# A change to a kernel

A Trainium2 kernel in raw Bass. Each change is traced through the code before it is run; then its result is given, and at the end why.

## The inputs

From the reference program:

~~~python
D_MODEL = 1024
BATCH = 1
SEQ = 1024
DEPTH = 2
CTX_LEN = 256
GRID_W = 64
F32 = jnp.float32
GLA_HEADS = 4
GLA_DK = 64
GLA_DV = 64
GLA_GATE_RANK = 16
GLA_GATE_NORM = 16.0
GLA_CHUNK = 64
DIFF_HEADS = 4
DIFF_DH = 32
DIFF_DV = 2 * DIFF_DH
SWA_HEADS = 8
SWA_KV_HEADS = 2
SWA_Q_PER_KV = SWA_HEADS // SWA_KV_HEADS
SWA_DH = 64
WINDOW = 128
BLOCK = 128
ROPE_BASE = 10000.0
GLA_QK_W = GLA_HEADS * GLA_DK
GLA_V_W = GLA_HEADS * GLA_DV
DIFF_QK_W = DIFF_HEADS * 2 * DIFF_DH
DIFF_V_W = DIFF_HEADS * DIFF_DV
SWA_Q_W = SWA_HEADS * SWA_DH
SWA_KV_W = SWA_KV_HEADS * SWA_DH
IN_SPLITS = (GLA_QK_W, GLA_QK_W, GLA_V_W, GLA_V_W, GLA_GATE_RANK, GLA_GATE_RANK,
             DIFF_QK_W, DIFF_QK_W, DIFF_V_W, SWA_Q_W, SWA_KV_W, SWA_KV_W)
IN_WIDTH = 2 * GLA_QK_W + 2 * GLA_V_W + 2 * GLA_GATE_RANK + 2 * DIFF_QK_W + DIFF_V_W + SWA_Q_W + 2 * SWA_KV_W
MIX_WIDTH = GLA_V_W + DIFF_V_W + SWA_Q_W
FFN_HIDDEN = ((8 * D_MODEL // 3 + 255) // 256) * 256
def setup_inputs(seed: int = 0) -> dict:
    key = jax.random.key(seed)
    ks = jax.random.split(key, 20)
    D = D_MODEL
    def nrm(k, shape, s):
        return jax.random.normal(k, shape, F32) * s
    return {
        'x': nrm(ks[0], (BATCH, SEQ, D), 1.0),
        'c': nrm(ks[1], (BATCH, D), 1.0),
        'ctx': nrm(ks[2], (BATCH, CTX_LEN, D), 1.0),
        'c_ctx': nrm(ks[3], (D,), 1.0),
        'w_ada': nrm(ks[4], (DEPTH, D, 6 * D), 0.5 * D ** -0.5),
        'b_ada': nrm(ks[5], (DEPTH, 6 * D), 0.02),
        'w_in': nrm(ks[6], (DEPTH, D, IN_WIDTH), D ** -0.5),
        'w_gla_gate': nrm(ks[7], (DEPTH, 2, GLA_GATE_RANK, GLA_QK_W), GLA_GATE_RANK ** -0.5),
        'b_gla_gate': nrm(ks[8], (DEPTH, 2, GLA_QK_W), 0.1),
        'gla_norm_g': 1.0 + nrm(ks[9], (DEPTH, GLA_DV), 0.02),
        'diff_lambda': nrm(ks[10], (DEPTH, 4, DIFF_DH), 0.1),
        'diff_norm_g': 1.0 + nrm(ks[11], (DEPTH, DIFF_DV), 0.02),
        'swa_sink': nrm(ks[12], (DEPTH, SWA_HEADS), 0.5),
        'w_out': nrm(ks[13], (DEPTH, MIX_WIDTH, D), MIX_WIDTH ** -0.5 * DN_BETA),
        'ln_g': 1.0 + nrm(ks[14], (DEPTH, 2, D), 0.02),
        'ln_b': nrm(ks[15], (DEPTH, 2, D), 0.02),
        'w_ffn_gate': nrm(ks[16], (DEPTH, D, FFN_HIDDEN), D ** -0.5),
        'w_ffn_up': nrm(ks[17], (DEPTH, D, FFN_HIDDEN), D ** -0.5),
        'w_ffn_down': nrm(ks[18], (DEPTH, FFN_HIDDEN, D), FFN_HIDDEN ** -0.5 * DN_BETA),
    }
def setup_inputs(seed=0):
    import zlib
    import numpy as np
    out = dict(_drawn_inputs(seed))
    spreads = {}
    factors = {'ctx': 5.035,
     'b_ada': 4.993,
     'w_gla_gate': 7.588,
     'b_gla_gate': 8.0,
     'gla_norm_g': 51.24,
     'diff_lambda': 8.0,
     'diff_norm_g': 44.266,
     'swa_sink': 200.0}
    for name, (base, spread) in spreads.items():
        noise = np.random.default_rng([zlib.crc32(name.encode()), seed]).standard_normal(out[name].shape)
        drawn = base * np.exp(spread * noise) if base else spread * noise
        out[name] = __import__('jax').numpy.asarray(drawn.astype(out[name].dtype))
    for name, factor in factors.items():
        out[name] = (out[name] * factor).astype(out[name].dtype)
    return out
~~~

## The kernel

This version passes the check below. Parts that the changes do not touch are left out, as marked.

~~~python
import math
from contextlib import ExitStack
import concourse.bass as bass
import concourse.mybir as mybir
F32 = mybir.dt.float32
F32R = mybir.dt.float32r
I32 = mybir.dt.int32
ALU = mybir.AluOpType
ACT = mybir.ActivationFunctionType
AX = mybir.AxisListType
P = 128
LAYERS = 2
D = 1024
KT = D // P
N_CTX, N_LAT = 256, 1024
T = N_CTX + N_LAT
# ... lines 17 to 60 left out
class Live:
    def __init__(self, r, units, before):
        self.r, self.units, self.before = r, units, before
        self.starts = before == 0
    def __call__(self, lag):
        return self.r - lag < self.units and (self.before is None or self.r - lag >= -self.before)
# ... lines 67 to 77 left out
def allocators(nc, ctx, phase):
    def sb(name, shape, dt=F32):
        return ctx.enter_context(nc.sbuf_tensor(name, shape, dt))
    def ps(name, shape):
        return ctx.enter_context(nc.psum_tensor(name, shape, F32))
# ... lines 83 to 108 left out
def first_norm(nc, t, res):
    with nc.cleanup_on_exit(), ExitStack() as ctx:
        sb, ps, sem = allocators(nc, ctx, "first_")
        uhi, ulo, ident, silu_c, weights = res["uhi"], res["ulo"], res["ident"], res["silu_c"], res["in_weights"]
# ... lines 113 to 139 left out
        normed, turned, u_done, hi_done, lo_pool, lo_dve = (
            sem("normed"), sem("turned"), sem("u_done"), sem("hi_done"), sem("lo_pool"), sem("lo_dve"))
# ... lines 142 to 146 left out
        def columns(u):
            tiles = GROUPS[units[u][0]]
            return slice(tiles[0] * P, (tiles[-1] + 1) * P)
        def parts(u):
            return slice(2 * units[u][1], 2 * units[u][1] + 2)
# ... lines 152 to 157 left out
        def _(sp):
# ... lines 159 to 161 left out
            def load_chunk(c):
                if c >= WR:
                    sp.wait_ge(product_done, c - WR + 1)
                cols = slice(c * BANK, (c + 1) * BANK)
                for j in range(4):
                    part = slice(c * BANK + j * P, c * BANK + (j + 1) * P)
# ... lines 168 to 181 left out
        def _(pool):
# ... lines 183 to 191 left out
            for u in range(len(units)):
                if not low_by_dve(u):
                    pool.wait_ge(hi_done, u + 1)
                    pool.tensor_tensor(ulo[:, parts(u), columns(u)], modulated(u), uhi[:, parts(u), columns(u)].bitcast(F32), ALU.subtract).then_inc(lo_pool, 1)
        @block.tensor
        def _(pe):
# ... lines 198 to 210 left out
            def turn(u):
                g, kp = units[u]
                pe.wait_ge(normed, GROUPS[g][-1] + 1)
                if u >= TURNS:
                    pe.wait_ge(u_done, u - TURNS + 1)
# ... lines 216 to 229 left out
        def _(act):
# ... lines 231 to 233 left out
            def normalize(i):
                act.wait_ge(nm_done, i + 1)
                act.activation(h[:, i, :], h[:, i, :], ACT.Identity, scale=rstd[:, i:i + 1], bias=nmu[:, i:i + 1]).then_inc(normed, 1)
            def deviation(i):
                act.wait_ge(mv_done, i + 1)
                act.activation(sd[:, i:i + 1], mv[:, i, 1:2], ACT.Sqrt, bias=eps[:, 0:1]).then_inc(sd_done, 1)
            for i in range(TILES):
                deviation(i)
                if i:
                    normalize(i - 1)
                if i == 2:
                    act.wait_ge(weights["raw_in"][0], 16)
                    act.copy(weights["whi"][:, 0, :, :], weights["raw"][:, 0, :].rearrange("p (k n) -> p k n", k=KT)).then_inc(weights["w_hi"], 1)
            normalize(TILES - 1)
            act.wait_ge(mods_done, MOD_CHUNKS)
            for u in range(len(units)):
# ... lines 250 to 258 left out
                m.then_inc(u_done, 1)
        @block.vector
        def _(dve):
# ... lines 262 to 267 left out
            def normalizers(i):
                dve.wait_ge(sd_done, i + 1)
                dve.reciprocal(rstd[:, i:i + 1], sd[:, i:i + 1]).then_inc(rs_done, 1)
                dve.wait_ge(rs_done, i + 1)
                dve.scalar_tensor_tensor(nmu[:, i:i + 1], mv[:, i, 0:1], -1.0, rstd[:, i:i + 1], ALU.mult, ALU.mult).then_inc(nm_done, 1)
# ... lines 273 to 277 left out
            def norms(tiles):
                for i in tiles:
                    statistics(i)
                    if i > tiles[0]:
                        normalizers(i - 1)
                normalizers(tiles[-1])
# ... lines 284 to 288 left out
            for u in range(len(units)):
                dve.wait_ge(u_done, u + 1)
                dve.tensor_copy(uhi[:, parts(u), columns(u)], modulated(u)).then_inc(hi_done, 1)
                if low_by_dve(u):
                    dve.wait_ge(hi_done, u + 1)
                    dve.tensor_tensor(ulo[:, parts(u), columns(u)], modulated(u), uhi[:, parts(u), columns(u)].bitcast(F32), ALU.subtract).then_inc(lo_dve, 1)
def norm_tiles(nc, t, res, kind, layer, tiles, last):
    with nc.cleanup_on_exit(), ExitStack() as ctx:
# ... lines 297 to 300 left out
        modulated = not last
# ... lines 302 to 310 left out
        uhi, ulo, ident = res["uhi"], res["ulo"], res["ident"]
# ... lines 312 to 325 left out
        if attn:
# ... lines 327 to 331 left out
            Y = ps(nm + "y", [P, 2, D])
# ... lines 333 to 358 left out
        turned, u_done, u_hi, u_lo = sem("turned"), sem("u_done"), sem("u_hi"), sem("u_lo")
# ... lines 360 to 382 left out
        def dst_rows(i, u):
            if last:
# ... lines 385 to 447 left out
        def _(pe):
            def step(i, r, live):
                if attn and live(PROD):
# ... lines 451 to 455 left out
                    for k, half in order:
                        if first:
                            pe.wait_ge(wo_lo, k + 1)
                        cols = slice(half * BANK, (half + 1) * BANK)
                        mm = product(pe, Y[:, s, cols], mhi[:, s, k, :], mlo[:, s, k, :],
# ... lines 461 to 470 left out
                if live(NEXT) and not late(i, r - NEXT):
# ... lines 472 to 474 left out
                    wait_count(pe, u_done, count(i, u) - 2)
# ... lines 476 to 481 left out
        def _(dve):
# ... lines 483 to 500 left out
            def normalizers(i, u, j):
                s = u % 2
                inverse(i, u, j)
                dve.scalar_tensor_tensor(nmu[:, s, j:j + 1], mv[:, s, j, 0:1], -1.0, rstd[:, s, j:j + 1], ALU.mult, ALU.mult).then_inc(nm_done[j], 1)
            def step(i, r, live):
                if post and live(NEXT) and not late(i, r - NEXT):
                    normalizers(i, r - NEXT, 1)
                if post and live(SUM):
# ... lines 509 to 512 left out
                    if attn:
                        dve.wait_ge(y_done, count(i, u))
                        y = Y[:, s, :]
# ... lines 516 to 535 left out
                if not post and live(SPLIT):
                    u, s = r - SPLIT, (r - SPLIT) % 2
                    dve.wait_ge(u_done, count(i, u))
                    dve.tensor_copy(uhi[:, :, bass.ds(i * 2 * P + u * P, P)], x[:, s, :].rearrange("p (k n) -> p k n", k=KT)).then_inc(u_hi, 1)
                if not post and live(NEXT):
                    normalizers(i, r - NEXT, 1)
# ... lines 542 to 550 left out
        def _(act):
            act.wait_ge(eps_set, 1)
            if attn:
                act.wait_ge(mix_in, 16)
                act.copy(mhi[:, 0, :, :], mix[:, 0, :, :]).then_inc(mix_hi, 1)
                for k in range(KT):
                    act.wait_ge(wo_in[k % NS], 16 * (k // NS + 1))
                    act.copy(wohi[:, k, :], staging[k % NS]).then_inc(wo_hi, 1)
# ... lines 559 to 561 left out
            def deviation(i, u, j):
                s = u % 2
                act.wait_ge(mv_done[j], count(i, u))
                act.activation(sd[:, s, j:j + 1], mv[:, s, j, 1:2], ACT.Sqrt, bias=eps[:, 0:1]).then_inc(sd_done[j], 1)
            def normalize(i, u):
                s = u % 2
                act.wait_ge(nm_done[1], count(i, u))
                wait_count(act, u_lo, count(i, u) - 2)
                act.activation(x[:, s, :], h[:, s, :], ACT.Identity, scale=rstd[:, s, 1:2], bias=nmu[:, s, 1:2]).then_inc(normed[1], 1)
            def step(i, r, live):
                if post and live(NEXT) and not late(i, r - NEXT):
                    normalize(i, r - NEXT)
                if attn and live(0) and not first_tile(i, r):
# ... lines 575 to 577 left out
                    act.copy(mhi[:, s, :, :], mix[:, 0, :, :]).then_inc(mix_hi, 1)
                if live(SPLIT) and not late(i, r - SPLIT):
# ... lines 580 to 584 left out
                    m.then_inc(u_done, 1)
                if post and live(SUM) and not late(i, r - SUM):
                    deviation(i, r - SUM, 0)
                if post and live(SPLIT) and not late(i, r - SPLIT):
                    u, s = r - SPLIT, (r - SPLIT) % 2
                    act.wait_ge(u_done, count(i, u))
                    act.copy(uhi[:, :, bass.ds(i * 2 * P + u * P, P)], x[:, s, :].rearrange("p (k n) -> p k n", k=KT)).then_inc(u_hi, 1)
                if post and live(SUM) and not late(i, r - SUM):
                    deviation(i, r - SUM, 1)
                if not post and live(NEXT):
                    deviation(i, r - NEXT, 1)
                    normalize(i, r - NEXT)
            stagger(act, step)
        @block.gpsimd
        def _(pool):
# ... lines 600 to 611 left out
            def step(i, r, live):
# ... lines 613 to 616 left out
                if modulated and live(SPLIT) and not late(i, r - SPLIT):
                    u, s = r - SPLIT, (r - SPLIT) % 2
                    at = bass.ds(i * 2 * P + u * P, P)
                    pool.wait_ge(u_hi, count(i, u))
                    pool.tensor_tensor(ulo[:, :, at], x[:, s, :].rearrange("p (k n) -> p k n", k=KT), uhi[:, :, at].bitcast(F32), ALU.subtract).then_inc(u_lo, 1)
            stagger(pool, step)
def input_projection(nc, t, res, layer, begun, loaded):
    with nc.cleanup_on_exit(), ExitStack() as ctx:
        sb, ps, sem = allocators(nc, ctx, f"in{layer}_")
        nm = f"in{layer}_"
        uhi, ulo, ident = res["uhi"], res["ulo"], res["ident"]
# ... lines 628 to 694 left out
        def _(sp):
# ... lines 696 to 708 left out
            def pass_ranks():
# ... lines 710 to 713 left out
                for base in (0, 64):
                    rows = slice(GATE_RANK, 2 * GATE_RANK)
# ... lines 716 to 725 left out
            def store_heads(n):
                m = ropes(n)
                sp.wait_ge(out_lo, m + 1)
                rows = slice((IN_ORDER[n] - PLAIN_TILES) * P, (IN_ORDER[n] - PLAIN_TILES + 1) * P)
# ... lines 730 to 751 left out
        def _(pool):
# ... lines 753 to 762 left out
            def split(n):
                s = n % 2
                pool.wait_ge(w_hi, n + 1)
                pool.tensor_tensor(wlo[:, s, :, :], raw[:, s, :].rearrange("p (k n) -> p k n", k=KT),
                                   whi[:, s, :, :].bitcast(F32), ALU.subtract).then_inc(w_ready, 1)
# ... lines 768 to 770 left out
            split(1)
            split_values("A")
            split(2)
            split_values("B")
            for n in range(3, IN_TILES):
                split(n)
            pool.wait_ge(pad_out, 48)
        @block.tensor
        def _(pe):
            def take_bank(u, c):
                k = earlier_in_bank(u, c)
                if k is not None:
                    pe.wait_ge(evacuated, k + 1)
                return acc[:, bank(u, c), :]
            def tile(n):
                s = n % 2
                pe.wait_ge(*split_done(n))
                for c, (t0, tn) in enumerate(chunks_of(n)):
                    out = take_bank(n, c)
                    for k in range(KT):
                        mm = product(pe, out[:, 0:tn], whi[:, s, k, :], wlo[:, s, k, :],
                                     uhi[:, k, t0:t0 + tn], ulo[:, k, t0:t0 + tn], k == 0, k == KT - 1)
# ... lines 793 to 799 left out
            def values(g):
                w = VALUES[g]
                pe.wait_ge(v_ready[g], 1)
                for c, (t0, tn) in enumerate(chunks_of(g)):
                    out = take_bank(g, c)
                    for k in range(KT):
                        cols = slice(k * w, (k + 1) * w)
                        mm = product(pe, out[:, 0:w], uhi[:, k, t0:t0 + tn], ulo[:, k, t0:t0 + tn],
# ... lines 808 to 813 left out
            def gate_logits(j):
# ... lines 815 to 821 left out
                for half in range(2):
                    rows = slice(64 * half, 64 * half + 33)
# ... lines 824 to 834 left out
        def _(act):
            def split(n):
                s = n % 2
                act.wait_ge(raw_in[s], n // 2 * 16 + 16)
                if n >= 2:
                    act.wait_ge(chunk_done, number_of_last(n - 2) + 1)
                act.copy(whi[:, s, :, :], raw[:, s, :].rearrange("p (k n) -> p k n", k=KT)).then_inc(w_hi, 1)
            def split_values(g):
                act.wait_ge(v_in[g], 16)
                act.copy(vhi[g][:, :], vraw[g]).then_inc(v_hi[g], 1)
            def evacuate(n, first, end):
                for c, (t0, tn) in list(enumerate(chunks_of(n)))[first:end]:
                    act.wait_ge(chunk_done, number[(n, c)] + 1)
                    act.copy(stage[:, n % 2, t0:t0 + tn], acc[:, bank(n, c), 0:tn]).then_inc(evacuated, 1)
# ... lines 849 to 853 left out
            def finish_plain(n):
                s, rows = n % 2, slice(IN_ORDER[n] * P, (IN_ORDER[n] + 1) * P)
# ... lines 856 to 859 left out
                if n == LAST:
                    first, last = chunks_of(n)[0], chunks_of(n)[-1]
# ... lines 862 to 865 left out
                    a, b = last[0], last[0] + last[1]
# ... lines 867 to 873 left out
            def copy_ranks(g):
                n = min(4, TILES - 4 * g)
                act.wait_ge(z_turned, 4 * g + n)
                act.copy(zt[:, 4 * g * P:(4 * g + n) * P], GL[0:2 * GATE_RANK, g % 2, 0:n * P]).then_inc(z_copied, 1)
            def finish_values(g):
                to, w = (V_GLA, V_DIFF) if g == "A" else (V_DIFF, VALUES["B"])
                for c in range(TILES):
# ... lines 881 to 885 left out
                    act.copy(vstage[k % 4][:, 0:VALUES[g]], acc[:, bank(g, c), 0:VALUES[g]]).then_inc(evacuated, 1)
# ... lines 887 to 902 left out
            def high_gates(j):
# ... lines 904 to 907 left out
                act.copy(ghi[:, :, :], gate[:, :, :]).then_inc(ghi_done, 1)
            for n in range(1 if begun else 0, 2):
                split(n)
            split_values("A")
            for u in units:
# ... lines 913 to 919 left out
                if u + 2 < IN_TILES:
                    split(u + 2)
# ... lines 922 to 992 left out
def load_differential_keys(sp, t, dst, h, done):
    rows = slice(HEAD_DK + 64 * h, HEAD_DK + 64 * h + 64)
# ... lines 995 to 1000 left out
def gated_linear_attention(nc, t, res, layer, tiles):
    with nc.cleanup_on_exit(), ExitStack() as ctx:
# ... lines 1003 to 1007 left out
        HALF = P // 2
# ... lines 1009 to 1074 left out
        at = {name: n for n, name in enumerate(order)}
# ... lines 1076 to 1102 left out
        def chunk(c):
            return slice(c * P, (c + 1) * P)
        def halves(ap, m):
            return ap.rearrange("p (n h m) -> p n h m", h=2, m=m)
        UP, DOWN = slice(0, HALF), slice(HALF, P)
        @block.sync
        def _(sp):
# ... lines 1110 to 1114 left out
            def keys_and_queries(h):
                for rows, a, b in ((UP, T_GK, T_GQ), (DOWN, T_GQ, T_GK)):
# ... lines 1117 to 1142 left out
        def _(pool):
# ... lines 1144 to 1150 left out
            pool.memset(side[DOWN, 1:2], 1.0).then_inc(side_set, 1)
            pool.wait_ge(side_set, 3)
            pool.wait_ge(zeroed, 2)
            def decays(h):
# ... lines 1155 to 1161 left out
                pool.tensor_copy(dec[DOWN, h % 2, 1:2], ends[DOWN, 0:1]).then_inc(dec_done, 1)
                pool.wait_ge(dec_done, 3 * h + 2)
                pool.tensor_copy(dec[DOWN, h % 2, 2:9], ends[DOWN, 9:2:-1]).then_inc(dec_done, 1)
# ... lines 1165 to 1181 left out
        def _(pe):
# ... lines 1183 to 1203 left out
            def keys(h):
# ... lines 1205 to 1207 left out
                for c in range(NCH):
# ... lines 1209 to 1211 left out
                    mm = pe.transpose(bslot(s, c), XAB[DOWN, h % 2, 0, chunk(c)], ident[DOWN, DOWN])
# ... lines 1213 to 1215 left out
            def diagonal(h):
                s = slot(("diagonal", h))
                for c in range(C0, C0 + NA // 2):
                    if c == 4:
                        pe.wait_ge(bank_left, left(("diagonal", h)) + 1)
                    for rows, c_ in ((UP, c), (DOWN, c + NA // 2)):
# ... lines 1222 to 1225 left out
            def states(h):
# ... lines 1227 to 1230 left out
                for j in range(NCH - 1):
                    for rows, c in ((UP, j), (DOWN, BACK[j])):
# ... lines 1233 to 1243 left out
            def output(h):
# ... lines 1245 to 1247 left out
                rows = slice(HALF * (h % 2), HALF * (h % 2) + HALF)
# ... lines 1249 to 1251 left out
                for k in range(NA):
# ... lines 1253 to 1262 left out
                    if b != 1:
                        mm = pe.matmul(U[rows, s, chunk(b)], S[DOWN, h % 2, BACK.index(b), :], XAB[DOWN, h % 2, 1, chunk(b)],
# ... lines 1265 to 1277 left out
            def root(i):
                s = slot(("root", i))
                pe.wait_ge(rs_done, i + 1)
                for c in ASKED:
                    for half, rows in enumerate((UP, DOWN)):
# ... lines 1283 to 1321 left out
        def _(act):
# ... lines 1323 to 1338 left out
            def take_output(h):
                act.wait_ge(unit_done, made(("output", h)))
                rows = slice(HALF * (h % 2), HALF * (h % 2) + HALF)
                act.activation(out[rows, h // 2, t0:], U[rows, at[("output", h)] % 2, t0:T], ACT.Copy, scale=0.125).then_inc(act_took, 1)
            def take_keys(h):
# ... lines 1344 to 1347 left out
                act.copy(KT_[:, :, UP], U[:, s, 0:T // 2].rearrange("p (c n) -> p c n", n=HALF)).then_inc(act_took, 1)
                act.copy(KT_[:, :, DOWN], U[:, s, 3 * BANK - T // 2:3 * BANK].rearrange("p (c n) -> p c n", n=HALF)).then_inc(act_took, 1)
            def take_level(h, l):
# ... lines 1351 to 1354 left out
                for n in range(HALF // m):
                    lo, hi = slice(2 * m * n, 2 * m * n + m), slice(2 * m * n + m, 2 * m * n + 2 * m)
                    act.copy(A[lo, h % 2, C0:, hi], u[lo, :, hi]).then_inc(act_took, 1)
                    act.copy(A[hi, h % 2, C0:, lo], u[hi, :, lo]).then_inc(act_took, 1)
# ... lines 1359 to 1524 left out
def load_local_keys_and_values(sp, t, local, layer):
    heads = t["heads"]
    sp.dma_start(local["V"][:, :, :], t["vals"][:, V_SWA:V_SWA + P].rearrange("(c p) f -> p c f", p=P)).then_inc(local["v_in"], 16)
    for half in range(2):
        rows = slice(64 * half, 64 * half + 64)
# ... lines 1530 to 1533 left out
def sliding_window_attention(nc, t, res, layer, tiles):
    with nc.cleanup_on_exit(), ExitStack() as ctx:
# ... lines 1536 to 1568 left out
        scores, shifted, exp_done = sem("scores"), sem("shifted"), sem("exp_done")
# ... lines 1570 to 1608 left out
        def _(sp):
            def load_chunk(n):
# ... lines 1611 to 1614 left out
                cols = slice(c * BANK, (c + 1) * BANK)
                sp.dma_start(W[:, n % AR, :, :], t["w_ada"][l].rearrange("(k p) n -> p k n", p=P)[:, :, cols]).then_inc(w_in[n % AR], 16)
                for j in range(4):
                    part = slice(c * BANK + j * P, c * BANK + (j + 1) * P)
# ... lines 1619 to 1649 left out
        def _(pe):
            pe.wait_ge(k_in, 64)
            def score(n, j):
# ... lines 1653 to 1656 left out
                if u >= 2:
                    pe.wait_ge(shifted, u - 1)
                st = qhl[:, b % Q_RING, 2 * j + g, :]
                local = slice((tile - 1) * P, (tile + 2) * P)
# ... lines 1661 to 1676 left out
            def weigh(b, c):
                last = c == key_tiles[2 * b] - 1
# ... lines 1679 to 1686 left out
                for g in range(2):
                    x = first_turn[2 * b + g] + c
                    rows = slice(64 * g, 64 * g + 64)
                    mm = pe.matmul(O[rows, b % 2, :], V[:, key_tile(2 * b, c), rows], pT[:, x % PTS, :], start=(c == 0), stop=last)
# ... lines 1691 to 1704 left out
            for s in range(len(slots)):
# ... lines 1706 to 1708 left out
                if c % 2 == 0 and chunk_of(m, c) is not None:
# ... lines 1710 to 1716 left out
        def _(act):
            def exponential(n, j):
                u = n * J + j
                keys = keys_of(n)
                act.wait_ge(shifted, u + 1)
# ... lines 1722 to 1726 left out
            def take(m, c):
# ... lines 1728 to 1731 left out
                act.copy(pT[:, x % PTS, :], TR[:, x % 2, :]).then_inc(act_copied, 1)
# ... lines 1733 to 1735 left out
            def output(b):
# ... lines 1737 to 1739 left out
                act.copy(oT[:, b % 2, :], O[:, b % 2, :]).then_inc(o_done, 1)
            def store_chunk(n):
                l, c = chunks[n]
                act.wait_ge(row_done, n + 1)
                for j in range(4):
                    part = slice(c * BANK + j * P, c * BANK + (j + 1) * P)
                    act.dma_start(t["mod"][l, :, part], R[32 * j:32 * j + 2, n % AR, :]).then_inc(row_out[n % AR], 16)
            def store(b):
                tile = groups[2 * b][1]
                act.wait_ge(o_done, b + 1)
                for g in range(2):
                    rows = slice(4 * P + g * 256, 4 * P + g * 256 + 256)
                    act.dma_start(t["mix"][rows, tile * P:(tile + 1) * P].rearrange("(j p) n -> p j n", p=64),
                                  oT[64 * g:64 * g + 64, b % 2, :].rearrange("p (j n) -> p j n", j=J)).then_inc(stored[b % 2], 16)
            for s in range(len(slots)):
# ... lines 1755 to 1768 left out
                if s >= 2 and c % 2 == 0 and chunk_of(m, c) is not None:
# ... lines 1770 to 1775 left out
        def _(dve):
# ... lines 1777 to 1780 left out
            def shift(n, j):
# ... lines 1782 to 1790 left out
                dve.tensor_tensor_reduce(sneg[:, u % 2, 0:keys], SC[:, u % 2, 256:256 + keys], bias[:, variant(tile), 0:keys], -scale,
                                         nsink[:, h:h + 1], ALU.add, ALU.min, neg[:, n % RING, j:j + 1]).then_inc(shifted, 1)
            def sink_argument(n):
                g = groups[n][2]
                dve.wait_ge(shifted, J * (n + 1))
# ... lines 1796 to 1817 left out
            for s in range(len(slots)):
# ... lines 1819 to 1828 left out
                if s >= 1 and c % 2 == 0 and chunk_of(m, c) is not None:
                    row(m // 2, chunk_of(m, c))
def differential_attention(nc, t, res, layer, tiles):
    with nc.cleanup_on_exit(), ExitStack() as ctx:
# ... lines 1833 to 1987 left out
        def _(act):
            act.dma_start(V[:, :, :], t["vals"][0:T, V_DIFF:V_DIFF + 2 * P].rearrange("(c p) f -> p c f", p=P)).then_inc(v_in, 16)
            def step(i, r, live):
# ... lines 1991 to 1997 left out
                def take(u, g):
# ... lines 1999 to 2002 left out
                    act.copy(WT[:, u % 2, a * P:(a + n) * P], TR[:, g % 2, 0:n * P]).then_inc(copied[g], 1)
# ... lines 2004 to 2041 left out
        def _(dve):
# ... lines 2043 to 2059 left out
            def step(i, r, live):
                if live(0):
                    maximum(i, r, 0)
                if live(1):
                    u, b = r - 1, (r - 1) % 2
                    at = (tile_of(i, u), slice(u % H, u % H + 1))
# ... lines 2066 to 2070 left out
                if live(WEIGH):
                    u = r - WEIGH
                    h = u % H
                    rows, other = slice(64 * (h % 2), 64 * (h % 2) + 64), slice(64 - 64 * (h % 2), 128 - 64 * (h % 2))
# ... lines 2075 to 2085 left out
            seen = slice(tiles[0], TILES)
# ... lines 2087 to 2099 left out
def swiglu(nc, t, res, layer, last):
    with nc.cleanup_on_exit(), ExitStack() as ctx:
        sb, ps, sem = allocators(nc, ctx, f"ffn{layer}_")
        nm = f"ffn{layer}_"
        uhi, ulo, Y, ident = res["uhi"], res["ulo"], res["y"], res["ident"]
        G = FFN_GROUPS
        passes = [[CHUNKS[0]] if last else [CHUNKS[0], CHUNKS[2]], [CHUNKS[1]]]
        WIDTH = sum(tn for _, tn in passes[0])
        Q = 2 * G
        HIDDEN = 3 * WIDTH if not last else 4 * WIDTH
# ... lines 2110 to 2112 left out
        NT = len(normed_tiles)
        left_tiles = [tt for t0, tn in passes[1] for tt in range(t0 // P, (t0 + tn) // P)]
        NL = len(left_tiles)
        all_tiles = normed_tiles + left_tiles
        group_of = [1 + 3 * k // 2 for k in range(NT)]
# ... lines 2118 to 2120 left out
        sg = sb(nm + "silu", [P, 2, BANK])
# ... lines 2122 to 2146 left out
        UP = ps(nm + "up", [P, 2, BANK])
# ... lines 2148 to 2158 left out
        turned, u_done, u_hi, u_lo, u_rest = sem("turned"), sem("u_done"), sem("u_hi"), sem("u_lo"), sem("u_rest")
# ... lines 2160 to 2165 left out
        LATE = len(late_tiles)
# ... lines 2167 to 2169 left out
        def stream(k):
            return 0 if all_tiles[k] < CTX_TILES else 1
        def x_of(k):
            return xs[(k - NT) % 2] if k >= NT else x
        def turned_of(k):
            return turns[(k - NT) % 2] if k >= NT else TR
        def chunks_of(q, f):
            return passes[q // G]
        def columns(q, f, c):
            first = sum(tn for _, tn in chunks_of(q, f)[:c])
            return slice(first, first + chunks_of(q, f)[c][1])
# ... lines 2181 to 2193 left out
        GATE, UPPER, DOWN = (0, 2), (1, 3), (4, 5)
        order = []
        for q in range(Q):
            order += [(q, GATE[0]), (q, UPPER[0])]
            if 0 < q < Q - 1:
                order += [(q - 1, j) for j in DOWN]
            order += [(q, GATE[1]), (q, UPPER[1])]
        order += [(Q - 2, j) for j in DOWN]
        order += [(Q - 1, j) for j in DOWN]
# ... lines 2203 to 2207 left out
        def norm_tile(q):
            return group_of.index(q - G) if q - G in group_of else None
        @block.sync
        def _(sp):
# ... lines 2212 to 2218 left out
            def load_residual(k):
                if k:
                    sp.wait_ge(summed, k)
                tt = all_tiles[k]
# ... lines 2223 to 2225 left out
            def store(k):
                tt = all_tiles[k]
                sp.wait_ge(h_done, k + 1)
                rows = t["out"][(tt - CTX_TILES) * P:(tt - CTX_TILES + 1) * P, :] if last else t["h_next"][tt * P:(tt + 1) * P, :]
                sp.dma_start(rows, Y[:, tt, :]).then_inc(h_out, 16)
# ... lines 2231 to 2238 left out
            for q in range(Q):
                if 0 < q <= LATE:
                    store_late(q - 1)
                if q == LATE + 1:
# ... lines 2243 to 2246 left out
                load_weight(q, UPPER[0])
                if q == 0:
                    load_late_constants()
                if 0 < q < Q - 1:
                    load_weight(q - 1, DOWN[0])
                    load_weight(q - 1, DOWN[1])
                if q - 1 - G in group_of:
                    store(norm_tile(q - 1))
                load_weight(q, GATE[1])
                load_weight(q, UPPER[1])
                k = norm_tile(q)
                if k is not None and k + 1 < NT:
                    load_residual(k + 1)
            for q in range(Q - 2, Q):
                load_weight(q, DOWN[0])
                load_weight(q, DOWN[1])
            assert order[:2] == [(0, 0), (0, 1)]
            sp.wait_ge(*split_done(Q * 6 - 1))
            if not last:
                for n in range(2):
                    load_projection_tile(sp, t, res["ring"], layer + 1, n)
            for m in range(NL):
                if m == 2:
                    sp.wait_ge(y_done, y_group(Q - 2))
                if m == 0:
                    sp.wait_ge(late_out, 16 * LATE)
                    sp.wait_ge(late_normed, LATE)
                sp.dma_start(residuals[m], t["h_mid"][left_tiles[m] * P:(left_tiles[m] + 1) * P, :]).then_inc(left_in[m], 16)
            for m in range(NL):
                store(NT + m)
            sp.wait_ge(h_out, 16 * (NT + NL))
        @block.scalar
        def _(act):
            def split(q, j):
                w = weight(q, j)
                if w >= 3:
                    before, i = order[w - 3]
                    if i in GATE:
                        act.wait_ge(gate_done, last_unit(before, GATE.index(i)) + 1)
                    elif i in UPPER:
                        act.wait_ge(up_done, last_unit(before, UPPER.index(i)) + 1)
                    else:
                        act.wait_ge(y_done, y_group(before))
                act.wait_ge(raw_in[w % 2], (w // 2 + 1) * 16)
                act.copy(whi[:, w % 3, :], raw[:, w % 2, :]).then_inc(w_hi, 1)
            def silu(q, f):
                for c, (t0, tn) in enumerate(chunks_of(q, f)):
                    n = unit(q, f, c)
                    act.wait_ge(gate_done, n + 1)
                    if n >= 2:
                        act.wait_ge(hid_ready, n - 1)
                    act.activation(sg[:, n % 2, 0:tn], GT[:, n % 2, 0:tn], ACT.Silu).then_inc(silu_done, 1)
            def deviation(k, j):
                act.wait_ge(mv_done[j], k + 1)
                if k:
                    act.wait_ge(rs_done[j], k)
                act.activation(sd[:, j:j + 1], mv[:, j, 1:2], ACT.Sqrt, bias=eps[:, 0:1]).then_inc(sd_done[j], 1)
            def normalize(k):
                act.wait_ge(nm_done, k + 1)
                if k:
                    act.wait_ge(u_lo, k if k <= NT else k - 1)
                else:
                    act.wait_ge(late_lo, LATE)
                act.activation(x_of(k)[:, :], Y[:, all_tiles[k], :], ACT.Identity, scale=rstd[:, 1:2], bias=nmu[:, 0:1]).then_inc(normed, 1)
            def modulate(k, parts=range(KT)):
                act.wait_ge(turned, k + 1)
                for i in parts:
# ... lines 2314 to 2319 stand in the diff
                    act.wait_ge(late_rs_done, 2 * (k - 1) + j + 1)
                act.activation(late_sd[:, j:j + 1], late_mean[:, j, 1:2], ACT.Sqrt, bias=eps[:, 0:1]).then_inc(late_sd_done, 1)
            def late_normalize(k):
                act.wait_ge(late_nm_done, k + 1)
                if k:
                    act.wait_ge(late_lo, k)
                act.activation(x[:, :], late_h[:, k, :], ACT.Identity, scale=late_rstd[:, 1:2], bias=late_nmu[:, 0:1]).then_inc(late_normed, 1)
            def late_modulate(k):
                act.wait_ge(late_plus, 1)
                act.wait_ge(late_turned, k + 1)
                for i in range(KT):
                    m = act.activation(x[:, i * P:(i + 1) * P], TR[:, i, :], ACT.Identity, scale=late_scale[:, i:i + 1], bias=late_shift[:, i:i + 1])
                m.then_inc(late_u, 1)
                at = slice(late_tiles[k] * P, (late_tiles[k] + 1) * P)
                act.wait_ge(late_u, k + 1)
                act.copy(uhi[:, :, at], x[:, :].rearrange("p (k n) -> p k n", k=KT)).then_inc(late_hi, 1)
            split(0, GATE[0])
            split(0, UPPER[0])
            act.wait_ge(eps_set, 1)
            late_deviation(0, 0)
            for q in range(Q):
                k = norm_tile(q)
                turning = k is not None and not last
                silu(q, 0)
                if 0 < q < Q - 1:
                    split(q - 1, DOWN[1])
                if q < LATE:
                    if q:
                        late_deviation(q, 0)
                    late_deviation(q, 1)
# ... lines 2350 to 2358 stand in the diff
                    split(q + 1, GATE[0])
# ... lines 2360 to 2382 stand in the diff
                if not last:
                    if m:
                        modulate(k - 1)
                        high_part(k - 1)
                    deviation(k, 1)
                    normalize(k)
            if not last:
                modulate(NT + NL - 1, range(KT // 2))
                high_part(NT + NL - 1)
        @block.gpsimd
        def _(pool):
            pool.memset(eps[:, :], EPS).then_inc(eps_set, 1)
            def late_low_part(k):
                at = slice(late_tiles[k] * P, (late_tiles[k] + 1) * P)
                pool.wait_ge(late_hi, k + 1)
                pool.tensor_tensor(ulo[:, :, at], x[:, :].rearrange("p (k n) -> p k n", k=KT), uhi[:, :, at].bitcast(F32), ALU.subtract).then_inc(late_lo, 1)
            def split(q, j):
                w = weight(q, j)
                pool.wait_ge(w_hi, w + 1)
                pool.tensor_tensor(wlo[:, w % 3, :], raw[:, w % 2, :], whi[:, w % 3, :].bitcast(F32), ALU.subtract).then_inc(w_ready, 1)
            def hidden(q, f):
                for c, (t0, tn) in enumerate(chunks_of(q, f)):
                    n = unit(q, f, c)
                    cols = slice(hidden_at(q, f) + columns(q, f, c).start, hidden_at(q, f) + columns(q, f, c).stop)
                    pool.wait_ge(mul_done, n + 1)
                    pool.tensor_copy(hhi[:, cols], sg[:, n % 2, 0:tn]).then_inc(hid_hi, 1)
                    pool.wait_ge(hid_hi, n + 1)
                    pool.tensor_tensor(hlo[:, cols], sg[:, n % 2, 0:tn], hhi[:, cols].bitcast(F32), ALU.subtract).then_inc(hid_ready, 1)
            def low_part(k):
                at = slice(all_tiles[k] * P, (all_tiles[k] + 1) * P)
                pool.wait_ge(u_hi, k + 1)
                pool.tensor_tensor(ulo[:, :, at], x_of(k)[:, :].rearrange("p (k n) -> p k n", k=KT), uhi[:, :, at].bitcast(F32), ALU.subtract).then_inc(u_lo, 1)
            split(0, UPPER[0])
            if not last:
                for st in range(2):
# ... lines 2418 to 2432 stand in the diff
                else:
                    split(q - 1, DOWN[0])
                    split(q - 1, DOWN[1])
                hidden(q, 1)
                if q < Q - 2:
                    split(q, DOWN[0])
            split(Q - 1, DOWN[0])
            split(Q - 1, DOWN[1])
        @block.tensor
        def _(pe):
            def turn(k):
                pe.wait_ge(normed, k + 1)
                if k == 0:
                    pe.wait_ge(late_u, LATE)
                if k > NT:
                    pe.wait_ge(u_done, k - 1)
                for i in range(KT):
                    mm = pe.transpose(turned_of(k)[:, i, :], x_of(k)[:, i * P:(i + 1) * P], ident[:, :])
                mm.then_inc(turned, 1)
            def gate_and_up(q, f):
                for j, bank, done, freed in ((GATE[f], GT, gate_done, silu_done), (UPPER[f], UP, up_done, mul_done)):
                    w = weight(q, j)
                    high, low = [a[:, w % 3, :].rearrange("p (k n) -> p k n", k=KT) for a in (whi, wlo)]
                    pe.wait_ge(*split_done(w))
                    for c, (t0, tn) in enumerate(chunks_of(q, f)):
                        n = unit(q, f, c)
                        if n >= 2:
                            pe.wait_ge(freed, n - 1)
                        for k in range(KT):
                            mm = product(pe, bank[:, n % 2, 0:tn], high[:, k, :], low[:, k, :],
                                         uhi[:, k, t0:t0 + tn], ulo[:, k, t0:t0 + tn], k == 0, k == KT - 1)
                        mm.then_inc(done, 1)
            def down(q):
                pe.wait_ge(*split_done(weight(q, DOWN[1])))
                for n, (c, tt, at) in enumerate(tiles_of(q)):
                    pe.wait_ge(hid_ready, unit(q, 1, c) + 1)
                    for half in range(2):
# ... lines 2470 to 2472 left out
                        cols = slice(half * BANK, (half + 1) * BANK)
                        for f in range(2):
                            w, rows = weight(q, DOWN[f]) % 3, slice(hidden_at(q, f) + at, hidden_at(q, f) + at + P)
# ... lines 2476 to 2478 left out
                    if q == Q - 1 and n == 2 and not last:
                        turn(NT)
            def late_turn(k):
                pe.wait_ge(late_normed, k + 1)
                if k:
                    pe.wait_ge(late_u, k)
                for i in range(KT):
                    mm = pe.transpose(TR[:, i, :], x[:, i * P:(i + 1) * P], ident[:, :])
                mm.then_inc(late_turned, 1)
            for q in range(Q):
                if q == G:
                    pe.wait_ge(late_lo, LATE)
                gate_and_up(q, 0)
                if 0 < q < Q - 1:
# ... lines 2493 to 2501 stand in the diff
                pe.wait_ge(silu_done, last_unit(Q - 1, 1) + 1)
                for m in range(1, NL):
                    turn(NT + m)
        @block.vector
        def _(dve):
            def statistics(k, j):
                y = Y[:, all_tiles[k], :]
                for half in range(2):
                    dve.bn_stats(stats[:, j, half, :], y[:, half * BANK:(half + 1) * BANK]).then_inc(st_done[j], 1)
                dve.wait_ge(st_done[j], 2 * (k + 1))
                dve.bn_aggr(mv[:, j, :], stats[:, j, :, :]).then_inc(mv_done[j], 1)
# ... lines 2513 to 2518 left out
            def normalizers(k):
                inverse(k, 1)
                dve.scalar_tensor_tensor(nmu[:, 0:1], mv[:, 1, 0:1], -1.0, rstd[:, 1:2], ALU.mult, ALU.mult).then_inc(nm_done, 1)
            def residual(k):
                y = Y[:, all_tiles[k], :]
                dve.wait_ge(gate_in, 16 * len({stream(i) for i in range(k + 1)}))
                dve.wait_ge(y_added, y_group(G - 1) if k < NT else y_count(Q - 1, k - NT, 1))
                dve.tensor_tensor(y, y, gate[:, :], ALU.mult).then_inc(gated, 1)
                dve.wait_ge(gated, k + 1)
                if k < NT:
                    dve.wait_ge(h_in, 16 * (k + 1))
                else:
                    dve.wait_ge(left_in[k - NT], 16)
# ... lines 2532 to 2552 stand in the diff
                    dve.wait_ge(silu_done, n + 1)
                    dve.wait_ge(up_done, n + 1)
                    dve.tensor_tensor(sg[:, n % 2, 0:tn], UP[:, n % 2, 0:tn], sg[:, n % 2, 0:tn], ALU.mult).then_inc(mul_done, 1)
            def accumulate(q, n):
                tt = tiles_of(q)[n][1]
                for half in range(2):
                    cols = slice(half * BANK, (half + 1) * BANK)
                    dve.wait_ge(y_done, y_count(q, n, half))
                    if q % G == 0:
                        dve.tensor_copy(Y[:, tt, cols], ACC[:, half, :]).then_inc(y_added, 1)
                    else:
                        if n == 0 and half == 0:
                            dve.wait_ge(y_added, y_group(q - 1))
                        dve.tensor_tensor(Y[:, tt, cols], ACC[:, half, :], Y[:, tt, cols], ALU.add).then_inc(y_added, 1)
# ... lines 2567 to 2586 left out
                dve.scalar_tensor_tensor(late_h[:, k, :], late_h[:, k, :], late_rstd[:, 0:1], late_lnb[:, :], ALU.mult, ALU.add).then_inc(late_done, 1)
                dve.wait_ge(late_done, k + 1)
                late_statistics(k, 1)
                late_inverse(k, 1)
                dve.scalar_tensor_tensor(late_nmu[:, 0:1], late_mean[:, 1, 0:1], -1.0, late_rstd[:, 1:2], ALU.mult, ALU.mult).then_inc(late_nm_done, 1)
            dve.wait_ge(w_hi, 1)
            dve.tensor_tensor(wlo[:, 0, :], raw[:, 0, :], whi[:, 0, :].bitcast(F32), ALU.subtract).then_inc(w_first, 1)
            for q in range(Q):
                k = norm_tile(q)
                if q < LATE:
                    late_norm(q)
# ... lines 2598 to 2614 stand in the diff
            def low_part(k):
                at = slice(all_tiles[k] * P, (all_tiles[k] + 1) * P)
                dve.wait_ge(u_hi, k + 1)
                dve.tensor_tensor(ulo[:, :, at], x_of(k)[:, :].rearrange("p (k n) -> p k n", k=KT), uhi[:, :, at].bitcast(F32), ALU.subtract).then_inc(u_lo, 1)
            for m in range(NL + 1):
                k = NT + m
                if m < NL:
                    accumulate(Q - 1, m)
                if m and not last:
# ... lines 2624 to 2629 stand in the diff
                        normalizers(k)
                        low_part(k - 1)
                        break
                    low_part(k - 1)
            if not last:
                k = NT + NL - 1
                dve.wait_ge(turned, k + 1)
                for i in range(KT // 2, KT):
                    m = dve.tensor_scalar(x_of(k)[:, i * P:(i + 1) * P], turned_of(k)[:, i, :],
                                          scale[:, stream(k), i:i + 1], shift[:, stream(k), i:i + 1], ALU.mult, ALU.add)
                m.then_inc(u_rest, 1)
                low_part(k)
def build(nc, t):
    with ExitStack() as outer:
        outer.enter_context(nc.allow_non_contiguous_dma(reason="columns of modulation and gate biases: a few KB"))
        ident = outer.enter_context(nc.sbuf_tensor("ident", [P, P], F32))
        res = {"ident": ident, "silu_c": outer.enter_context(nc.sbuf_tensor("silu_c", [P, KT, 2], F32))}
# ... lines 2647 to 2653 left out
        def operand(ctx, name):
            res["uhi"] = ctx.enter_context(nc.sbuf_tensor(name + "_uhi", [P, KT, T], F32R))
            res["ulo"] = ctx.enter_context(nc.sbuf_tensor(name + "_ulo", [P, KT, T], F32R))
        everything = list(range(TILES))
        for layer in range(LAYERS):
            last = layer == LAYERS - 1
            tiles = everything[CTX_TILES:] if last else everything
# ... lines 2661 to 2674 left out
            with nc.cleanup_on_exit(), ExitStack() as ctx:
                operand(ctx, f"second{layer}")
                res["ring"] = raw_ring(nc, ctx, layer)
                with ExitStack() as inner:
                    res["late_h"] = inner.enter_context(nc.sbuf_tensor(f"late{layer}_h", [P, 2, D], F32))
                    norm_tiles(nc, t, res, "attention", layer, tiles, False)
                    res["y"] = inner.enter_context(nc.sbuf_tensor(f"y{layer}", [P, TILES, D], F32))
                    swiglu(nc, t, res, layer, last)
                if not last:
# ... lines 2684 to 2735 left out
    at = np.cumsum([0, 256, 256, 256, 256, 16, 16, 256, 256, 256, 512, 128, 128])
# ... lines 2737 to 2774 left out
~~~

## The check

Each version is built for the chip and then run in the instruction-level simulator with its race detector on. The run must end, and the outputs must be finite and agree with the reference within bounds. A version can fail by a data race, a semaphore race, a deadlock, NaN or inf, wrong values, a read of memory that it has not written, or a refusal by the build. The simulator fills memory that was never written with NaN and refuses most reads of bytes that still belong to an earlier tile.

## Change 1, to the kernel above

~~~diff
--- before.py
+++ after.py
@@ -2314,6 +2314,12 @@
                     m = act.activation(x_of(k)[:, i * P:(i + 1) * P], turned_of(k)[:, i, :], ACT.Identity,
                                        scale=scale[:, stream(k), i:i + 1], bias=shift[:, stream(k), i:i + 1])
                 m.then_inc(u_done, 1)
+            def high_part(k):
+                at = slice(all_tiles[k] * P, (all_tiles[k] + 1) * P)
+                act.wait_ge(u_done, k + 1)
+                if k == NT + NL - 1:
+                    act.wait_ge(u_rest, 1)
+                act.copy(uhi[:, :, at], x_of(k)[:, :].rearrange("p (k n) -> p k n", k=KT)).then_inc(u_hi, 1)
             def late_deviation(k, j):
                 act.wait_ge(late_mean_done, 2 * k + j + 1)
                 if k:
@@ -2350,9 +2356,6 @@
                     late_normalize(q)
                 if k is not None:
                     deviation(k, 0)
-                if turning:
-                    deviation(k, 1)
-                    normalize(k)
                 split(q, GATE[1])
                 split(q, UPPER[1])
                 if q + 1 < Q:
@@ -2360,23 +2363,21 @@
                 if q < LATE:
                     late_modulate(q)
                 if turning:
+                    deviation(k, 1)
+                    normalize(k)
+                silu(q, 1)
+                if q + 1 < Q:
+                    split(q + 1, UPPER[0])
+                if turning:
                     if k == 0:
                         act.wait_ge(one_plus, 1)
                     modulate(k)
-                silu(q, 1)
-                if q + 1 < Q:
-                    split(q + 1, UPPER[0])
+                    high_part(k)
                 if q < Q - 2:
                     split(q, DOWN[0])
             for q in range(Q - 2, Q):
                 split(q, DOWN[0])
                 split(q, DOWN[1])
-            def high_part(k):
-                at = slice(all_tiles[k] * P, (all_tiles[k] + 1) * P)
-                act.wait_ge(u_done, k + 1)
-                if k == NT + NL - 1:
-                    act.wait_ge(u_rest, 1)
-                act.copy(uhi[:, :, at], x_of(k)[:, :].rearrange("p (k n) -> p k n", k=KT)).then_inc(u_hi, 1)
             for m in range(NL):
                 k = NT + m
                 deviation(k, 0)
@@ -2418,15 +2419,15 @@
                     for dst, at in ((shift, 0), (scale, 1)):
                         pool.dma_start(dst[:, st, :], t["mod"][layer + 1, 1 - st, at * D:(at + 1) * D].rearrange("(k p) -> p k", p=P)).then_inc(const_in, 16)
             for q in range(Q):
-                if 0 < q <= LATE:
-                    late_low_part(q - 1)
-                if not last and norm_tile(q - 1) is not None:
-                    low_part(norm_tile(q - 1))
                 if 0 < q < Q - 1:
                     split(q - 1, DOWN[1])
                 split(q, GATE[1])
+                if 0 < q <= LATE:
+                    late_low_part(q - 1)
                 hidden(q, 0)
                 split(q, UPPER[1])
+                if not last and norm_tile(q - 1) is not None:
+                    low_part(norm_tile(q - 1))
                 if q + 1 < Q:
                     split(q + 1, GATE[0])
                     split(q + 1, UPPER[0])
@@ -2493,9 +2494,9 @@
                     down(q - 1)
                 if q < LATE:
                     late_turn(q)
+                gate_and_up(q, 1)
                 if norm_tile(q) is not None and not last:
                     turn(norm_tile(q))
-                gate_and_up(q, 1)
             down(Q - 2)
             down(Q - 1)
             if not last:
@@ -2532,21 +2533,19 @@
                 dve.scalar_tensor_tensor(y, hres[:, :] if k < NT else residuals[k - NT], ALPHA, y, ALU.mult, ALU.add).then_inc(summed, 1)
                 dve.wait_ge(summed, k + 1)
                 statistics(k, 0)
-            def shifted(k):
+            def centre(k):
                 y = Y[:, all_tiles[k], :]
                 dve.wait_ge(ln_in, 32)
                 dve.wait_ge(mv_done[0], k + 1)
                 dve.scalar_tensor_tensor(y, y, mv[:, 0, 0:1], lng[:, :], ALU.subtract, ALU.mult).then_inc(centered, 1)
+            def shifted(k):
+                y = Y[:, all_tiles[k], :]
                 inverse(k, 0)
                 dve.wait_ge(centered, k + 1)
                 dve.scalar_tensor_tensor(y, y, rstd[:, 0:1], lnb[:, :], ALU.mult, ALU.add).then_inc(h_done, 1)
                 if not last:
                     dve.wait_ge(h_done, k + 1)
                     statistics(k, 1)
-            def high_part(k):
-                at = slice(all_tiles[k] * P, (all_tiles[k] + 1) * P)
-                dve.wait_ge(u_done, k + 1)
-                dve.tensor_copy(uhi[:, :, at], x[:, :].rearrange("p (k n) -> p k n", k=KT)).then_inc(u_hi, 1)
             def multiply(q, f):
                 for c, (t0, tn) in enumerate(chunks_of(q, f)):
                     n = unit(q, f, c)
@@ -2598,17 +2597,17 @@
                 if q == LATE and not last:
                     dve.wait_ge(const_in, 64)
                     dve.tensor_scalar(scale[:, :, :], scale[:, :, :], 1.0, None, ALU.add).then_inc(one_plus, 1)
-                if not last and norm_tile(q - 1) is not None:
-                    high_part(norm_tile(q - 1))
                 if k is not None:
                     residual(k)
-                    shifted(k)
-                    if not last:
-                        normalizers(k)
+                    centre(k)
                 multiply(q, 0)
                 if 0 < q < Q - 1:
                     for n in range(len(tiles_of(q - 1))):
                         accumulate(q - 1, n)
+                if k is not None:
+                    shifted(k)
+                    if not last:
+                        normalizers(k)
                 multiply(q, 1)
             for n in range(len(tiles_of(Q - 2))):
                 accumulate(Q - 2, n)
@@ -2624,6 +2623,7 @@
                     normalizers(k - 1)
                 if m < NL:
                     residual(k)
+                    centre(k)
                     shifted(k)
                 if 0 < m < NL and not last:
                     if m == NL - 1:
~~~

### Trace

1. Hunks in order, all in `swiglu`.
 - ACT gains an early `high_part(k)`: reads `x_of(k)`, writes `uhi`, counts `u_hi`.
 - ACT loop: `deviation(k, 1)` and `normalize(k)` move below the GATE[1], UPPER[1] and next GATE[0] splits. `modulate(k)` moves behind `silu(q, 1)` and `split(q + 1, UPPER[0])`, and `high_part(k)` is added. The later definition goes.
 - Pool loop: `late_low_part(q - 1)` moves behind `split(q - 1, DOWN[1])` and `split(q, GATE[1])`; `low_part` moves behind `split(q, UPPER[1])`.
 - PE: `turn` goes behind `gate_and_up(q, 1)`.
 - DVE: `shifted` is divided into `centre` and `shifted`; DVE `high_part` goes; `shifted` and `normalizers` run after the accumulation.
 - DVE tail: `centre(k)` is added before `shifted(k)`.

2. Sizes. FFN_HIDDEN is 2816, which is 22 tiles of 128. Two tiles to a group would give G = 11 and Q = 22, though FFN_GROUPS is not printed. `group_of` starts 1, 2, 4, so norm tiles begin at q = G + 1. None falls in trips 0 and 1.

3. ACT `high_part`: does it wait for its own modulate? `act.wait_ge(u_done, k + 1)` follows `m.then_inc(u_done, 1)`, and Pool's `low_part` waits `u_hi` at k + 1. The DVE version copied the same bytes under `u_done`, so the writer changes but the chain stays.

4. DVE split: does `shifted` still have a centred y? It waits `centered` at k + 1, and `centre` waits `mv_done[0]`. Between them `accumulate(q - 1, n)` works on pass 1 tiles, while k is a pass 0 tile, so y is not shared.

5. ACT and DVE at a norm trip: can `deviation(k, 1)` wait in a circle? It needs `mv_done[1]` from `shifted`, after `multiply(q, 0)` and `accumulate(q - 1)`. Those need `silu(q, 0)` and PE `down(q - 1)`, both earlier on their engines; `inverse(k, 0)` needs ACT's `deviation(k, 0)`, also earlier. No circle appears there. PE's `turn` needs `normed`, issued before `silu(q, 1)`, so `modulate` can follow.

6. Pool's moved `late_low_part`: who waits for it? ACT does: `late_normalize(k)` has `if k: act.wait_ge(late_lo, k)`, because it overwrites the shared `x`. In the ACT loop `late_normalize(q)` stands before `split(q, GATE[1])`. Pool's `split` starts with `pool.wait_ge(w_hi, w + 1)`.

7. Weight numbers from `order`: (0,G0)=0, (0,U0)=1, (0,G1)=2, (0,U1)=3, (1,G0)=4, (1,U0)=5, (0,D0)=6, (0,D1)=7, (1,G1)=8.

8. Trip q = 0 on ACT: two splits before the loop, then G1, U1, (1,G0), `late_modulate(0)`, (1,U0) and (0,D0). `w_hi` reaches 7 and `late_hi` reaches 1. Pool in trip 0 calls no `late_low_part`, since `0 < q` is false; `late_lo` is 0.

9. Trip q = 1 on ACT: `silu(1, 0)`, then `split(0, DOWN[1])` makes `w_hi` 8. With LATE = 2, `late_normalize(1)` waits `late_lo` >= 1. The next split, (1,G1), is behind that wait.

10. Trip q = 1 on Pool: `split(0, DOWN[1])` needs `w_hi` >= 8 and goes. `split(1, GATE[1])` needs `w_hi` >= 9. Only ACT's `act.copy(whi...)` raises it, and ACT is stopped at 8. `late_low_part(0)`, the source of `late_lo`, is now behind this wait. The Trainium skill's PSUM page states that ScalarE and GpSimdE queues are strict FIFO, so neither engine can pass its wait.

11. Is LATE at least 2? Its list is left out, but `late_h` has shape `[P, 2, D]`, `late_h[:, k, :]` is indexed by k, and `if q: late_deviation(q, 0)` under `q < LATE` has a purpose only above one. Before the change Pool ran `late_low_part(q - 1)` first in the trip, which broke the circle.

12. Could another engine raise either count? DVE's own first split counts `w_first`, not `w_hi`; `late_lo` is raised only in `late_low_part` in the printed lines. Neither escape exists.

13. Forecast: ACT waits for `late_lo` 1 while Pool waits for `w_hi` 9, in trip 1 of the first feed-forward layer, on every schedule. The norm-trip moves close, and the circle comes before any of them runs. A hang is expected.

Verdict before the run: it deadlocks (chance of passing: 3 in 100).

### Result

The version deadlocked.

~~~text
DeadlockException: Deadlock detected!
simulate(): machine quiescent with 18 timeline(s) still parked — deadlock:
  core 0 I-11540: parked on SemWait { wait: SyncWait { sync_type: semaphore, id: 105, ant_name: Some("ffn0_w_ready"), wait_mode: sem_ge_imm, wait_value: Some(8), wait_reg: None }, receive_overhead_ns: 0 }
  core 0 I-11895: parked on SemWait { wait: SyncWait { sync_type: semaphore, id: 158, ant_name: Some("ffn0_late_lo"), wait_mode: sem_ge_imm, wait_value: Some(1), wait_reg: None }, receive_overhead_ns: 8 }
  core 0 I-12694: parked on SemWait { wait: SyncWait { sync_type: semaphore, id: 104, ant_name: Some("ffn0_w_hi"), wait_mode: sem_ge_imm, wait_value: Some(9), wait_reg: None }, receive_overhead_ns: 35 }
[cut]
~~~

## Trying a fix

Steps 9 and 10 found it. I-11895 is ACT's `ffn0_late_lo` >= 1 in `late_normalize(1)`; I-12694 is Pool's `ffn0_w_hi` >= 9 in `split(1, GATE[1])`. I-11540, `ffn0_w_ready` >= 8, needs that Pool split. The list is cut. `late_low_part` must precede that split.

~~~diff
--- before.py
+++ after.py
@@ -2422,7 +2422,7 @@
                 if 0 < q < Q - 1:
                     split(q - 1, DOWN[1])
-                split(q, GATE[1])
                 if 0 < q <= LATE:
                     late_low_part(q - 1)
+                split(q, GATE[1])
                 hidden(q, 0)
                 split(q, UPPER[1])
~~~

ACT copies `(0, DOWN[1])` before `late_normalize(1)`, so Pool's first split in trip 1 passes. `late_hi` was raised in trip 0, so `late_lo` reaches 1 and ACT goes on to raise `w_hi` to 9. No count or space changes. The risk is a second fault in the norm trips or the tail, which never ran; their printed waits appear to close, but the left-out lines could hide a race. Chance of passing: 86 in 100.

The patched version passed the check.

The run confirms that the circle is gone and that the norm trips and the tail, not reached in the failing run, end with correct values; the patched version was not run on a chip. The patch cures the fault. It gives up one part of the change: `late_low_part(q - 1)` no longer follows `split(q, GATE[1])`, though it still follows `split(q - 1, DOWN[1])`. Ahead of both, its place before the change, would also break the circle.

## Why change 1 failed

The rule comes from the code: `late_normalize(k)` waits `act.wait_ge(late_lo, k)` because it overwrites `x`, which `late_low_part(k - 1)` still reads. That call must therefore not stand behind a wait for a split that ACT issues after `late_normalize(k)`. Before the change the call stood first in Pool's trip, ahead of both splits.

A chip would hang as well (not run): the circle is in the program, and the Trainium skill's hang-debugging page lists unsatisfiable semaphore waits as a cause of hangs.

The trace in hindsight. Step 10 decided it, on the counts of steps 7 to 9, and these steps hold when recounted.

Step 11 inferred LATE from the shape of `late_h`, as its list is left out; the parked waits fit `late_normalize(1)` and show that ACT reached it, so LATE is above 1. Step 2 left FFN_GROUPS open, and the finding does not need it. The norm-trip moves of steps 3 to 5 were not reached in the failing run. They stand in the patched version, which passed.

To carry over. When a call that raises a semaphore is moved later on one engine's queue, list the waits it now stands behind, and check whether the engine that meets those waits is itself stopped earlier on that same semaphore, directly or through another engine. Run the first trips with the real counts, since the circle here closes in trip 1.
